# A change to a kernel

A Trainium2 kernel in raw Bass for eight cores. Each change is traced through the code before it is run; then its result is given, and at the end why.

## The inputs

From the reference program:

~~~python
D_MODEL = 1024
BATCH = 8
SEQ = 2048
DEPTH = 1
DEC_BATCH = 128
DEC_SEQ = 1
PAST_LEN = 16384
MIX_WIDTH = D_MODEL
MLSTM_WIDTH = MIX_WIDTH // 2
POOL_WIDTH = MIX_WIDTH - MLSTM_WIDTH
N_HEADS = 4
HEAD_DIM = MLSTM_WIDTH // N_HEADS
POOL_WINDOWS = (2, 4, 8, 16)
N_POOL_GROUPS = len(POOL_WINDOWS)
POOL_GROUP_DIM = POOL_WIDTH // N_POOL_GROUPS
POOL_BUF = max(POOL_WINDOWS) - 1
D_FF = 4 * D_MODEL
CHUNK = 64
EPS = 1e-6
IN_COLS = 4 * MLSTM_WIDTH + 2 * N_HEADS + POOL_WIDTH
def setup_inputs(seed: int = 0) -> dict:
    key = jax.random.key(seed)
    ks = jax.random.split(key, 24)
    nrm = jax.random.normal
    f32 = jnp.float32
    d = {}
    d['x_prompt'] = nrm(ks[0], (BATCH, SEQ, D_MODEL), f32)
    d['x_sample'] = nrm(ks[1], (DEC_BATCH, DEC_SEQ, D_MODEL), f32)
    d['c_prompt'] = nrm(ks[2], (BATCH, D_MODEL), f32)
    d['c_sample'] = nrm(ks[3], (DEC_BATCH, D_MODEL), f32)
    d['state_C'] = nrm(ks[4], (DEPTH, DEC_BATCH, N_HEADS, HEAD_DIM, HEAD_DIM), f32) * HEAD_DIM ** -0.5
    d['state_n'] = nrm(ks[5], (DEPTH, DEC_BATCH, N_HEADS, HEAD_DIM), f32) * 0.5
    d['state_m'] = nrm(ks[6], (DEPTH, DEC_BATCH, N_HEADS), f32)
    d['state_pool'] = nrm(ks[7], (DEPTH, DEC_BATCH, POOL_BUF, POOL_WIDTH), f32)
    d['w_ada'] = nrm(ks[8], (DEPTH, D_MODEL, 6 * D_MODEL), f32) * D_MODEL ** -0.5
    d['b_ada'] = nrm(ks[9], (DEPTH, 6 * D_MODEL), f32) * 0.02
    d['g_pre1'] = 1.0 + 0.05 * nrm(ks[10], (DEPTH, D_MODEL), f32)
    d['g_post1'] = 1.0 + 0.05 * nrm(ks[11], (DEPTH, D_MODEL), f32)
    d['w_in'] = nrm(ks[12], (DEPTH, D_MODEL, IN_COLS), f32) * D_MODEL ** -0.5
    d['b_ig'] = 0.1 * nrm(ks[13], (DEPTH, N_HEADS), f32)
    d['b_fg'] = jnp.linspace(3.0, 6.0, N_HEADS, dtype=f32)[None, :] + 0.1 * nrm(ks[14], (DEPTH, N_HEADS), f32)
    d['g_head'] = 1.0 + 0.05 * nrm(ks[15], (DEPTH, HEAD_DIM), f32)
    d['w_pool'] = nrm(ks[16], (DEPTH, N_POOL_GROUPS, POOL_GROUP_DIM, POOL_GROUP_DIM), f32) * POOL_GROUP_DIM ** -0.5
    d['pool_scale'] = 0.5 + 0.1 * nrm(ks[17], (DEPTH, POOL_WIDTH), f32)
    d['w_out'] = nrm(ks[18], (DEPTH, MIX_WIDTH, D_MODEL), f32) * MIX_WIDTH ** -0.5
    d['g_pre2'] = 1.0 + 0.05 * nrm(ks[19], (DEPTH, D_MODEL), f32)
    d['g_post2'] = 1.0 + 0.05 * nrm(ks[20], (DEPTH, D_MODEL), f32)
    d['w_up'] = nrm(ks[21], (DEPTH, D_MODEL, D_FF), f32) * D_MODEL ** -0.5
    d['w_down'] = nrm(ks[22], (DEPTH, D_FF, D_MODEL), f32) * D_FF ** -0.5
    return d
~~~

## The kernel

This version passes the check below. Parts that the changes do not touch are left out, as marked.

~~~python
import contextlib
import numpy as np
import concourse.bass as bass
import concourse.mybir as mybir
from concourse.bass_utils import run_bass_kernel_spmd
F32 = mybir.dt.float32
BF16 = mybir.dt.bfloat16
AF = mybir.ActivationFunctionType
ALU = mybir.AluOpType
AX = mybir.AxisListType
NCORES = 8
D = 1024
SEQ = 2048
NS = 16
NM = NS + 1
# ... lines 16 to 22 left out
MODS = [2, 3, 0, 1, 4, 5, 6, 7, 8, 9, 10, 11]
MODPOS = {t: n for n, t in enumerate(MODS)}
MI = {0: 0, 1: 1, 3: 2, 4: 3}
# ... lines 26 to 34 stand in the diff
    "dve_sample": ("s_ig", "s_fg", "s_g", "s_m", "s_w0", "s_wa0", "s_t", "s_qk", "s_d", "swk", "n0s", "qwT", "abd", "abcs", "tv",
                   "qCs", "tn", "s_ss", "tp", "hTs_p"),
    "act_sample": ("vb", "s_f", "s_wa", "s_e", "s_r", "s_og", "hTs_h", "zs"),
    "act_norm": ("hTa", "sq", "rs"),
    "act_mix": ("W", "wL", "q", "k", "v", "og", "u", "fge", "fgl", "aexp", "mcar", "ns", "Cbf", "hrs", "hh", "pout", "enm"),
    "pe_mix": ("P_ST", "P_KT", "P_NUM", "P_CU", "P_HH", "P_WP", "P_GT", "P_ptr"),
    "pe_z": ("P_XT", "P_G", "P_Q", "P_K", "P_V", "P_O", "P_U", "P_M", "P_MX", "P_silT"),
# ... lines 42 to 56 left out
    def up(self, name, *key, by=1):
        group = GROUP_OF.get(name, name)
        self.now[group] = self.now.get(group, 0) + by
        self.table[(name,) + key] = self.now[group]
        return self.sem(name), by
    def at(self, name, *key):
        if self.final:
            return self.sem(name), self.table[(name,) + key]
        return name, 0
# ... lines 66 to 74 left out
    def wait_ge(self, sem, value):
        if self.seen.get(sem.name, 0) < value:
            self.seen[sem.name] = value
            self.e.wait_ge(sem, value)
def build_nc():
# ... lines 80 to 98 left out
    muscr = nc.dram_tensor("muscr", [2, 4, 512], F32, kind="Internal").ap()
    x1scr = nc.dram_tensor("x1scr", [SEQ, D], F32, kind="Internal").ap()
    x1s_scr = nc.dram_tensor("x1s_scr", [NS, D], F32, kind="Internal").ap()
    gscr = nc.dram_tensor("gscr", [2, NM, D], F32, kind="Internal").ap()
    with contextlib.ExitStack() as st:
        C = Counts(nc, st)
        up, at = C.up, C.at
        sb = lambda name, shape, dt=F32: st.enter_context(nc.sbuf_tensor(name, shape, dt))
# ... lines 107 to 110 left out
        fv = lambda off, n: area32[:, off // 4:off // 4 + n]
# ... lines 112 to 115 left out
        uext = fv(49280, 4 * 272).rearrange("p (g t) -> p g t", g=4)
        sgt = fv(53632, 512)
        wt = [fv(55680 + 1088 * i, 272) for i in range(2)]
# ... lines 119 to 125 stand in the diff
        o = 65536 + 16384
        nsb = fv(o, 1032).rearrange("p (j h c) -> p j h c", j=2, h=4); o += 4128
        mixT = hv(o, 8 * TT).rearrange("p (k t) -> p k t", k=8); o += 4096
        yrow = fv(o, D); o += 4096
        vtok = [hv(o + 2064 * i, 2 * 516).rearrange("p (j h c) -> p j h c", j=2, h=4) for i in range(2)]; o += 4128
        sg = [hv(o + 2048 * i, 2 * 512).rearrange("p (j c) -> p j c", j=2) for i in range(2)]; o += 4096
        mua = fv(o, 4 * 512).rearrange("p (h w t) -> p h w t", h=4, w=2); o += 8192
        Wt = [fv(o + 2048 * j, 512).rearrange("p (h t) -> p h t", h=4) for j in range(2)]
        Wt2 = fv(o, 1024); o += 4096
        kw = [hv(o + 1024 * j, 512).rearrange("p (h t) -> p h t", h=4) for j in range(2)]; o += 2048
        SR = o
        wada = [fv(SR + 16384 * i, 4096).rearrange("p (k n) -> p k n", k=8) for i in range(2)]
        zs = fv(SR, ZCOLS)[0:NS, :]
        xs_row = fv(SR, D)[0:NS, :]
        n0s = fv(SR + 10272, 512)[0:NS, :]
        tAs = fv(SR + 12320, 512); tBs = fv(SR + 14368, 512)
        GAs = fv(SR + 12320, D)[0:NS, :]
        qTs = fv(SR + 16416, 64).rearrange("p (h b) -> p h b", h=4)
        wkTs = fv(SR + 16672, 64).rearrange("p (h b) -> p h b", h=4)
        qwTs = fv(SR + 16416, 128)
        qCs = fv(SR + 16928, 64)
        abcs = fv(SR + 17184, 64).rearrange("p (b h) -> p b h", h=4)
        hist = fv(SR + 17440, 26 * NS)
        vb = hv(SR + 19104, 512)[0:NS, :]
        xs = fv(SR + 20128, D)[0:NS, :]
        C0s = [fv(SR + 24224 + 2048 * i, 512).rearrange("p (h e) -> p h e", h=4) for i in range(4)]
        o = SR + 32768
        XR = [fv(o + 4096 * s, D) for s in range(4)]; o += 16384
        RS = [fv(o + 4096 * s, D) for s in range(4)]; o += 16384
        SPARE = fv(o, D)
# ... lines 156 to 162 stand in the diff
        GA = fv(o, D); o += 4096
        assert o == AREA
        Wup = hv(0, 32768).rearrange("p (b k n) -> p b k n", b=8, k=8)
# ... lines 166 to 172 left out
        modall = sb("modall", [128, 4, 8, NM])
        modT = [modall[:, i, :, :] for i in range(4)]
        Cst = sb("Cst", [128, 4, 129]); Cbf = sb("Cbf", [128, 4, 129], BF16)
        ident = sb("ident", [128, 128]); identb = sb("identb", [128, 128], BF16)
        mbig = sb("mbig", [128, 128])
        wpool_b = sb("wpool_b", [128, 4, 128], BF16); pscol = sb("pscol", [128, 4]); ghcol = sb("ghcol", [128, 1])
        invcnt = sb("invcnt", [128, 4, 16]); wfix = sb("wfix", [128, 16])
        epsc = sb("epsc", [128, 1]); onec = sb("onec", [128, 1])
# ... lines 181 to 186 left out
        baT = sb("baT", [128, 48]); gT = sb("gT", [128, 16])
# ... lines 188 to 203 left out
        def bank(name, *key, evicts=(), fixed=None):
# ... lines 205 to 211 left out
            held[b] = evicts
            if (b in (4, 6)) and fixed is not None:
                held[b + 1] = evicts
            return banks[b], before
        def bank_of(name, *key):
            return banks[place[(name,) + key]]
# ... lines 218 to 222 left out
        def pe(e, w):
            def take(name, *key, evicts, fixed=None):
                bk, before = bank(name, *key, evicts=evicts, fixed=fixed)
                for s in before:
                    w.wait_ge(*at(*s))
                return bk
            def mod(t):
                n = MODPOS[t]
# ... lines 231 to 246 stand in the diff
                    bk = take("P_XT", i, kp, evicts=((("hTa" if kp % 2 else "hTd"), i, kp),))
                    w.wait_ge(*at("xn", i, 1))
                    for kk in range(2):
                        k = 2 * kp + kk
                        for r in range(2):
                            ins = e.transpose(out=bk[:, kk * TT + r * 128:kk * TT + (r + 1) * 128], in_=XR[slot(i, r)][:, k * 128:(k + 1) * 128], identity=ident[:, :])
# ... lines 253 to 255 left out
            def zf(name, i, a, col, evict):
                bk = take(name, i, a, evicts=(evict,))
# ... lines 258 to 263 left out
            def zt(name, i, j, col, evict):
                bk = take(name, i, j, evicts=(evict,))
# ... lines 266 to 306 left out
            def ktr(c):
# ... lines 308 to 310 left out
                w.wait_ge(*at("identb")); w.wait_ge(*at("k", i, 1))
# ... lines 312 to 314 left out
            def num(c):
                i, j = c // 2, c % 2
                take("P_NUM", c, evicts=(("ns", c),), fixed=4)
                w.wait_ge(*at("qa", c)); w.wait_ge(*at("STb", c)); w.wait_ge(*at("v", i, j)); w.wait_ge(*at("vtok1"))
                w.wait_ge(*(at("Cbf0") if c == 0 else at("Cbf", c - 1)))
# ... lines 320 to 564 left out
        def act(e, w):
# ... lines 566 to 583 left out
            def aff(i):
                w.wait_ge(*at("modx", 1, 1)); w.wait_ge(*at("modx", 3, 2))
                for kp in (1, 3):
                    w.wait_ge(*at("P_XT", i, kp))
                    for kk in range(2):
                        k = 2 * kp + kk
                        e.activation(out=hT[:, k, :], in_=two(bank_of("P_XT", i, kp))[:, kk, :], func=AF.Identity,
                                     scale=modT[1][:, k, NS:NM], bias=modT[0][:, k, NS:NM]).then_inc(*up("hTa", i, kp))
# ... lines 592 to 598 left out
            def gates(i):
                w.wait_ge(*at("P_G", i)); w.wait_ge(*at("gb1"))
                if i > 0:
                    w.wait_ge(*at("P_GT", i - 1))
                e.activation(out=Ug[:, :], in_=bank_of("P_G", i)[0:4, TT:2 * TT], func=AF.Exp, scale=-1.0, bias=gb[:, 1:2]).then_inc(*up("fge", i))
                w.wait_ge(*at("fge", i)); w.wait_ge(*at("onec"))
                e.activation(out=Ug[:, :], in_=Ug[:, :], func=AF.Ln, bias=onec[0:4, :]).then_inc(*up("fgl", i))
            def decay(i):
                w.wait_ge(*at("mscan", i)); w.wait_ge(*at("cinit"))
# ... lines 608 to 624 left out
            def vv(i, j):
                w.wait_ge(*at("P_V", i, j))
                if i < 2:
                    w.wait_ge(*at("vtok1"))
                else:
                    w.wait_ge(*at("P_CU", 2 * (i - 2) + 1)); w.wait_ge(*at("P_NUM", 2 * (i - 2) + 1))
                e.activation(out=vtok[i % 2][:, j, :, 0:128], in_=bank_of("P_V", i, j).rearrange("p (h c) -> p h c", h=4), func=AF.Copy).then_inc(*up("v", i, j))
            def oo(i, j):
# ... lines 633 to 636 left out
                e.activation(out=sgt, in_=bank_of("P_O", i, j), func=AF.Exp, scale=-1.0).then_inc(*up("og", i, j, 0))
                w.wait_ge(*at("og", i, j, 0)); w.wait_ge(*at("onec"))
                e.activation(out=sgt, in_=sgt, func=AF.Ln, bias=onec[:, :]).then_inc(*up("og", i, j, 1))
# ... lines 640 to 643 left out
            def uu(i, a):
                w.wait_ge(*at("P_U", i, a))
                w.wait_ge(*(at("halo", i) if i else at("halo0")))
                e.activation(out=uext[:, 2 * a:2 * a + 2, 16:272], in_=two(bank_of("P_U", i, a)), func=AF.Copy).then_inc(*up("u", i, a))
# ... lines 648 to 698 left out
            def aff2(t):
                w.wait_ge(*at("modx", 7, 1)); w.wait_ge(*at("modx", 9, 2))
                if t >= 2:
                    w.wait_ge(*at("P_UP", t - 2, 15))
                for kp in (1, 3):
                    w.wait_ge(*at("P_XT2", t, kp))
                    for kk in range(2):
                        k = 2 * kp + kk
                        e.activation(out=hn2T[t % 2][:, k, :], in_=two(bank_of("P_XT2", t, kp))[:, kk, :], func=AF.Identity,
                                     scale=modT[3][:, k, NS:NM], bias=modT[2][:, k, NS:NM]).then_inc(*up("hTa", "m", t, kp))
            def relu(t, u):
                w.wait_ge(*at("P_UP", t, u))
                n = t * 16 + u
                if n >= 3:
# ... lines 713 to 719 stand in the diff
            def post(key, kname, Pn, col):
                for half in range(2):
                    w.wait_ge(*at(kname, *key, half))
                    square(smx[0:Pn, col + half:col + half + 1], bank_of(kname, *key, half)[0:Pn, :], Pn, 512, "m" if kname == "P_DN" else "ms", *key, half)
# ... lines 724 to 731 left out
            def s_in():
                w.wait_ge(*at("ldxs"))
                s_norm("x", xs)
                for q in range(6):
                    ncol = 512 if q < 5 else ZCOLS - 2560
                    w.wait_ge(*at("P_zs", q))
                    e.activation(out=zs[:, q * 512:q * 512 + ncol], in_=bank_of("P_zs", q)[0:NS, 0:ncol], func=AF.Copy).then_inc(*up("zs", q))
                e.activation(out=vb, in_=zs[:, CV:CV + 512], func=AF.Copy).then_inc(*up("vb"))
            def s_gates():
# ... lines 741 to 743 left out
                e.activation(out=S(20, 24), in_=S(20, 24), func=AF.Ln, bias=onec[0:NS, :]).then_inc(*up("s_f", 1))
# ... lines 745 to 747 left out
            def s_sig():
# ... lines 749 to 751 left out
                e.activation(out=tBs[0:NS, :], in_=tBs[0:NS, :], func=AF.Ln, bias=onec[0:NS, :]).then_inc(*up("s_og", 1))
# ... lines 753 to 772 left out
            e.activation(out=sil, in_=call, func=AF.Exp, scale=-1.0).then_inc(*up("silexp"))
# ... lines 774 to 846 left out
            for t in range(NTILE):
# ... lines 848 to 850 left out
                if t == 1:
                    w.wait_ge(*at("P_UPs")); w.wait_ge(*at("sqf_p", 1, 15)); w.wait_ge(*at("sqf_d", 1, 14))
                    e.activation(out=rt[0], in_=bank_of("P_UPs"), func=AF.Relu).then_inc(*up("relu", "s"))
# ... lines 854 to 857 left out
                    aff2(t + 1)
                post((t, 1), "P_DN", 128, 56)
                if t == 1:
# ... lines 861 to 885 stand in the diff
                    w.wait_ge(*at("modx", t, 0)); w.wait_ge(*at("gT"))
                    e.tensor_scalar(out=dst, in0=dst, scalar1=1.0, scalar2=None, op0=ALU.add).then_inc(*up("modx", t, 1))
                    w.wait_ge(*at("modx", t, 1))
                    e.tensor_tensor(out=dst, in0=dst, in1=gT[:, g0:g0 + 4].unsqueeze(2).to_broadcast([128, 4, NM]), op=ALU.mult).then_inc(*up("modx", t, 2))
                else:
                    C.table[("modx", t, 1)] = C.table[("modx", t, 0)]
            def pn(i):
                w.wait_ge(*at("rs", "x", i, 1))
# ... lines 894 to 897 left out
            def aff(i):
                w.wait_ge(*at("modx", 1, 1)); w.wait_ge(*at("modx", 3, 2))
                for kp in (0, 2):
                    w.wait_ge(*at("P_XT", i, kp))
                    for kk in range(2):
                        k = 2 * kp + kk
                        e.tensor_scalar(out=hT[:, k, :], in0=two(bank_of("P_XT", i, kp))[:, kk, :], scalar1=modT[1][:, k, NS:NM],
                                        scalar2=modT[0][:, k, NS:NM], op0=ALU.mult, op1=ALU.add).then_inc(*up("hTd", i, kp))
            def gates(i):
                w.wait_ge(*at("fgl", i)); w.wait_ge(*at("onec")); w.wait_ge(*at("cinit"))
# ... lines 908 to 910 left out
                e.tensor_tensor_scan(out=negB[:, :], data0=one, data1=Ug[:, :], initial=carry[:, 1:2], op0=ALU.mult, op1=ALU.add).then_inc(*up("nscan", i))
                w.wait_ge(*at("nscan", i)); w.wait_ge(*at("gb0"))
                e.scalar_tensor_tensor(out=Ug[:, :], in0=bank_of("P_G", i)[0:4, 0:TT], scalar=gb[:, 0:1], in1=negB[:, :], op0=ALU.add, op1=ALU.add).then_inc(*up("Uig", i))
# ... lines 914 to 920 left out
            def cols(i):
# ... lines 922 to 924 left out
                e.tensor_copy(out=ucol[i % 2][:, :, :, :].rearrange("p j w h -> p (j w h)"), in_=bank_of("P_GT", i)[:, 0:16]).then_inc(*up("ucol", i))
# ... lines 926 to 944 left out
            def state(c):
# ... lines 946 to 949 left out
                else:
                    w.wait_ge(*at("Cst0"))
                for h in range(4):
                    e.scalar_tensor_tensor(out=Cst[:, h, :], in0=Cst[:, h, :], scalar=mua[:, h, 1, j * 128 + 127:j * 128 + 128],
                                           in1=cuv[:, h, 0:129], op0=ALU.mult, op1=ALU.add).then_inc(*up("Cst", c, h))
            def heads(i):
# ... lines 956 to 958 left out
                e.tensor_reduce(out=smx[:, 16:24], in_=Wt2.rearrange("p (a c) -> p a c", a=8), axis=AX.X, op=ALU.add).then_inc(*up("hss", i))
# ... lines 960 to 969 left out
                e.scalar_tensor_tensor(out=s8, in0=smx[:, 16:24], scalar=1.0 / 128, in1=s8, op0=ALU.mult, op1=ALU.add).then_inc(*up("hd", i, 3))
# ... lines 971 to 974 left out
            def pooled(i, g):
# ... lines 976 to 982 left out
                if i == 0:
                    w.wait_ge(*at("invcnt"))
                    if g > 0:
                        w.wait_ge(*at("pooled", i, g - 1))
                    e.tensor_tensor(out=wfix[:, :], in0=fin[:, 16:32], in1=invcnt[:, g, :], op=ALU.mult).then_inc(*up("pooled", i, g, "f"))
                    w.wait_ge(*at("pooled", i, g, "f"))
                    e.tensor_tensor(out=pooledT[:, g, 0:16], in0=wfix[:, :], in1=uext[:, g, 16:32], op=ALU.subtract).then_inc(*up("pooled", i, g))
            def yo(i, r):
# ... lines 991 to 994 left out
                e.tensor_tensor(out=smx[:, 44 + r:45 + r], in0=smx[:, c:c + 1], in1=smx[:, c + 1:c + 2], op=ALU.add).then_inc(*up("ss", "y", i, r))
                w.wait_ge(*at("rs", "y", i, r, 1))
# ... lines 997 to 1002 left out
            def pn2(t):
                w.wait_ge(*at("rs", "xm", t, 1))
                for r in range(2):
                    e.tensor_scalar(out=XR[2 + r], in0=XR[2 + r], scalar1=smx[:, 50 + r:51 + r], scalar2=None, op0=ALU.mult).then_inc(*up("xn", "m", t, r))
            def aff2(t):
                w.wait_ge(*at("modx", 7, 1)); w.wait_ge(*at("modx", 9, 2))
                if t >= 2:
                    w.wait_ge(*at("P_UP", t - 2, 15))
                for kp in (0, 2):
                    w.wait_ge(*at("P_XT2", t, kp))
                    for kk in range(2):
                        k = 2 * kp + kk
                        e.tensor_scalar(out=hn2T[t % 2][:, k, :], in0=two(bank_of("P_XT2", t, kp))[:, kk, :], scalar1=modT[3][:, k, NS:NM],
                                        scalar2=modT[2][:, k, NS:NM], op0=ALU.mult, op1=ALU.add).then_inc(*up("hTd", "m", t, kp))
# ... lines 1017 to 1024 left out
            def post(key, kname, Pn, col, n, ga, tag):
                yr = YR[n % 2][0:Pn, :]
                for half in range(2):
# ... lines 1028 to 1032 left out
                    e.tensor_tensor(out=yr[:, half * 512:(half + 1) * 512], in0=bank_of(kname, *key, half)[0:Pn, :], in1=ga[0:Pn, half * 512:(half + 1) * 512],
                                    op=ALU.mult).then_inc(*up("yg", *tag, half))
                w.wait_ge(*at("sq", *tag, 1))
                e.tensor_tensor(out=smx[0:Pn, col + 2:col + 3], in0=smx[0:Pn, col:col + 1], in1=smx[0:Pn, col + 1:col + 2], op=ALU.add).then_inc(*up("ss", *tag))
                w.wait_ge(*at("rs", *tag, 1)); w.wait_ge(*at("yg", *tag, 1)); w.wait_ge(*at(f"ldr{n % 2}", "m", n))
                e.scalar_tensor_tensor(out=yr, in0=yr, scalar=smx[0:Pn, col + 2:col + 3], in1=RES[n % 2][0:Pn, :],
                                       op0=ALU.mult, op1=ALU.add).then_inc(*up("y", n))
            def tail():
                w.wait_ge(*at("P_ptr")); w.wait_ge(*at("modx", 11, 0))
                e.tensor_copy(out=ptmp, in_=bank_of("P_ptr")[0:15, :]).then_inc(*up("ptr"))
                e.tensor_scalar(out=mfin[:, :], in0=negB[:, TT - 1:TT], scalar1=-1.0, scalar2=None, op0=ALU.mult).then_inc(*up("mfin"))
            def s_norm(tag):
                w.wait_ge(*at("sq", "s" + tag, 1))
                e.tensor_tensor(out=S(66, 67), in0=S(64, 65), in1=S(65, 66), op=ALU.add).then_inc(*up("ss", "s" + tag))
            def s_affine(which, ps_name):
                tv = tAs[:, 0:128].rearrange("p (k m) -> p k m", k=8)
                w.wait_ge(*at(ps_name))
                e.tensor_tensor(out=tv, in0=bank_of(ps_name)[:, 0:128].rearrange("p (k m) -> p k m", k=8), in1=modT[2 * which + 1][:, :, 0:NS],
                                op=ALU.mult).then_inc(*(up("hTs_m") if which == 0 else up("hTs_m", 2)))
                w.wait_ge(*(at("hTs_m") if which == 0 else at("hTs_m", 2)))
# ... lines 1053 to 1059 stand in the diff
                zq, zk = zs[:, CQ:CQ + 512], zs[:, CK:CK + 512]
                gates = zs[:, CIG:CIG + 8]
                t512, tB = tAs[0:NS, :], tBs[0:NS, :]
                w.wait_ge(*at("zs", 5)); w.wait_ge(*at("s1")); w.wait_ge(*at("s2")); w.wait_ge(*at("hTs", 0))
                e.tensor_tensor(out=S(16, 20), in0=gates[:, 0:4], in1=S(56, 60), op=ALU.add).then_inc(*up("s_ig"))
                e.tensor_tensor(out=S(20, 24), in0=gates[:, 4:8], in1=S(60, 64), op=ALU.add).then_inc(*up("s_fg"))
                e.tensor_tensor(out=t512, in0=zq, in1=zk, op=ALU.mult).then_inc(*up("s_t", 0))
                w.wait_ge(*at("s_t", 0))
                e.tensor_reduce(out=S(40, 44), in_=v4(t512), axis=AX.X, op=ALU.add).then_inc(*up("s_t", 1))
# ... lines 1069 to 1078 left out
                e.tensor_reduce(out=S(44, 48), in_=v4(t512), axis=AX.X, op=ALU.add).then_inc(*up("s_d", 0))
# ... lines 1080 to 1084 left out
                w.wait_ge(*at("ident"))
# ... lines 1086 to 1090 left out
                e.tensor_tensor(out=S(44, 48), in0=S(44, 48), in1=S(40, 44), op=ALU.add).then_inc(*up("s_d", 2))
# ... lines 1092 to 1099 left out
                e.tensor_tensor(out=n0s, in0=n0s, in1=tB, op=ALU.add).then_inc(*up("n0s", 1))
            def s_small2():
                w.wait_ge(*at("P_tq"))
                e.tensor_copy(out=qwTs, in_=bank_of("P_tq")[:, 0:128]).then_inc(*up("qwT"))
                e.tensor_copy(out=uTs.rearrange("p g b -> p (g b)"), in_=bank_of("P_tq")[:, 128:192]).then_inc(*up("tp", "u"))
# ... lines 1105 to 1107 left out
                for g in range(4):
                    n = 2 ** (g + 1) - 1
                    e.tensor_reduce(out=tp[:, g, :], in_=hist[:, h0[g]:h0[g] + n * NS].rearrange("p (b r) -> p b r", b=NS), axis=AX.X,
                                    op=ALU.add).then_inc(*up("tp", "r", g))
                w.wait_ge(*at("tp", "r", 3))
                e.tensor_tensor(out=tp, in0=tp, in1=uTs, op=ALU.add).then_inc(*up("tp", "a"))
# ... lines 1114 to 1118 left out
                e.tensor_copy(out=abcs.rearrange("p b h -> p (b h)"), in_=bank_of("P_ab")[:, 0:64]).then_inc(*up("abcs"))
# ... lines 1120 to 1122 left out
            def s_c(b):
                w.wait_ge(*at("P_mv", b))
                e.tensor_copy(out=qCs.rearrange("p (h b) -> p h b", h=4)[:, :, b], in_=bank_of("P_mv", b)[:, 0:4]).then_inc(*up("qCs", b))
# ... lines 1126 to 1132 left out
            def s_num():
# ... lines 1134 to 1136 left out
                e.tensor_tensor(out=v4(tn), in0=v4(bank_of("P_tqc")[0:NS, :]), in1=bc4(S(32, 36)), op=ALU.mult).then_inc(*up("tn", 0))
# ... lines 1138 to 1140 left out
                e.tensor_tensor(out=tn, in0=tn, in1=zv, op=ALU.add).then_inc(*up("tn", 2))
# ... lines 1142 to 1144 left out
                e.tensor_reduce(out=S(48, 52), in_=v4(zv), axis=AX.X, op=ALU.add).then_inc(*up("s_ss", 1))
                w.wait_ge(*at("s_ss", 1))
                e.scalar_tensor_tensor(out=S(48, 52), in0=S(48, 52), scalar=1.0 / 128, in1=S(44, 48), op0=ALU.mult, op1=ALU.add).then_inc(*up("s_ss", 2))
# ... lines 1148 to 1150 left out
            def s_out():
                for half in range(2):
                    w.wait_ge(*at("P_Ys", half)); w.wait_ge(*at("sq", "s", half)); w.wait_ge(*at("ldgas")); w.wait_ge(*at("tn", 9))
                    e.tensor_tensor(out=xs_row[:, half * 512:(half + 1) * 512], in0=bank_of("P_Ys", half)[0:NS, :], in1=GAs[:, half * 512:(half + 1) * 512],
                                    op=ALU.mult).then_inc(*up("yg", "s", half))
                w.wait_ge(*at("sq", "s", 1))
                e.tensor_tensor(out=S(66, 67), in0=S(64, 65), in1=S(65, 66), op=ALU.add).then_inc(*up("ss", "s"))
                w.wait_ge(*at("rs", "s", 1)); w.wait_ge(*at("yg", "s", 1))
                e.scalar_tensor_tensor(out=xs, in0=xs_row, scalar=S(66, 67), in1=xs, op0=ALU.mult, op1=ALU.add).then_inc(*up("x1s"))
                s_norm("x1")
                w.wait_ge(*at("rs", "sx1", 1)); w.wait_ge(*at("x1s"))
# ... lines 1162 to 1167 stand in the diff
            e.tensor_scalar(out=sil, in0=sil, scalar1=1.0, scalar2=None, op0=ALU.add).then_inc(*up("sil1"))
            w.wait_ge(*at("sil1"))
            e.reciprocal(out=sil, in_=sil).then_inc(*up("sil2"))
# ... lines 1171 to 1177 stand in the diff
            pn(1)
            gates(0); cols(0)
            aff(1)
# ... lines 1181 to 1263 left out
        def pool(e, w):
            def weights(c):
                i, j = c // 2, c % 2
                w.wait_ge(*at("mub", i)); w.wait_ge(*at("ucol", i)); w.wait_ge(*at("mbig"))
# ... lines 1268 to 1272 left out
                e.tensor_tensor(out=Wt[j], in0=Wt[j], in1=mbig[:, :].unsqueeze(1).to_broadcast([128, 4, 128]), op=ALU.add).then_inc(*up("D1", c))
# ... lines 1274 to 1279 left out
            def windows(i, groups):
                w.wait_ge(*at("u", i, 1))
                for g in groups:
                    for s in range(g + 1):
                        sh = 2 ** s
                        b = (START[g] + s) % 2
                        if s == 0:
# ... lines 1287 to 1290 left out
                            e.tensor_tensor(out=wt[b][:, sh:272], in0=uext[:, g, sh:272], in1=uext[:, g, 0:272 - sh], op=ALU.add).then_inc(*up("win", i, g, s))
                        else:
# ... lines 1293 to 1295 left out
                            e.tensor_tensor(out=wt[b][:, 2 * sh - 1:272], in0=wt[1 - b][:, 2 * sh - 1:272], in1=wt[1 - b][:, sh - 1:272 - sh],
                                            op=ALU.add).then_inc(*up("win", i, g, s))
# ... lines 1298 to 1306 left out
            def x1(i, r):
                w.wait_ge(*at("yg", i, r, 1)); w.wait_ge(*at(f"ldr{slot(i, r)}", i))
                e.tensor_tensor(out=RS[slot(i, r)], in0=yrow, in1=RS[slot(i, r)], op=ALU.add).then_inc(*up("x1", i, r))
            def s_c(b):
# ... lines 1311 to 1314 left out
                e.tensor_tensor(out=Cb, in0=Cb, in1=v4(tAs), op=ALU.add).then_inc(*up("C1", b))
# ... lines 1316 to 1326 left out
            e.memset(ident[:, :], 1.0).then_inc(*up("ident0"))
            w.wait_ge(*at("ident0"))
            e.affine_select(out=ident[:, :], in_=ident[:, :], pattern=[[-1, 128]], compare_op=ALU.is_equal, fill=0.0, base=0,
                            channel_multiplier=1).then_inc(*up("ident"))
            w.wait_ge(*at("ident"))
            e.dma_start(out=Win[:, :, 0:1024], in_=w_in[:, :, 0:1024]).then_inc(*up("c_win0", by=16))
# ... lines 1333 to 1338 stand in the diff
                            channel_multiplier=-1).then_inc(*up("mbig"))
            e.memset(epsc[:, :], EPS).then_inc(*up("epsc"))
            e.memset(onec[:, :], 1.0).then_inc(*up("onec"))
            e.memset(carry[:, :], 0.0).then_inc(*up("cinit"))
            e.iota(invcnt[:, 0, :], [[1, 16]], base=1, channel_multiplier=0, allow_small_or_imprecise_dtypes=True).then_inc(*up("cnt", 0))
            w.wait_ge(*at("cnt", 0))
            for g in range(1, 4):
                e.tensor_copy(out=invcnt[:, g, :], in_=invcnt[:, 0, :]).then_inc(*up("cnt", g))
            w.wait_ge(*at("cnt", 3))
            for g in range(4):
                e.tensor_scalar(out=invcnt[:, g, :], in0=invcnt[:, g, :], scalar1=float(2 ** (g + 1)), scalar2=None, op0=ALU.min).then_inc(*up("cnt", 4 + g))
            e.memset(vtok[0], 1.0).then_inc(*up("vtok0"))
            e.memset(vtok[1], 1.0).then_inc(*up("vtok1"))
            e.memset(Cst[:, :, :], 0.0).then_inc(*up("Cst0"))
            e.memset(Cbf[:, :, :], 0.0).then_inc(*up("Cbf0"))
            e.memset(uext[:, :, 0:16], 0.0).then_inc(*up("halo0"))
# ... lines 1355 to 1390 left out
        def sp(e, w):
            def ada(n):
                t = MODS[n]
                if n >= 2:
                    w.wait_ge(*at("P_M", MODS[n - 2]))
# ... lines 1396 to 1409 stand in the diff
                for r in range(2):
                    s = slot(i, r)
                    e.dma_start(out=XR[s], in_=x_p[i * TT + r * 128:i * TT + (r + 1) * 128, :]).then_inc(*up(f"ldx{s}", i, by=16))
            def rload(i):
                for r in range(2):
# ... lines 1415 to 1417 left out
                    elif i == 1:
                        w.wait_ge(*at("P_silT"))
# ... lines 1420 to 1427 left out
                    w.wait_ge(*at(f"stx{slot(t, r)}", t))
                    e.dma_start(out=XR[2 + r], in_=x1scr[t * TT + r * 128:t * TT + (r + 1) * 128, :]).then_inc(*up(f"ldxp{r}", t, by=16))
            def cload(b):
# ... lines 1431 to 1437 stand in the diff
                e.dma_start(out=C_s[b].rearrange("h d e -> d h e"), in_=C0s[b % 7]).then_inc(*up(f"stC{b % 7}", b, by=16))
                if b >= 2 and b + 5 < NS:
                    cload(b + 5)
# ... lines 1441 to 1445 left out
            e.dma_start(out=baT[:, :], in_=baT_in[:, :]).then_inc(*up("baT", by=16))
# ... lines 1447 to 1457 left out
            for i in range(NTILE):
# ... lines 1459 to 1466 left out
                if i == 4:
                    w.wait_ge(*at("P_M", 11))
# ... lines 1469 to 1493 left out
                if i in (0, 3):
                    keep(5 if i == 0 else 11)
# ... lines 1496 to 1502 stand in the diff
                    e.dma_start(out=pool_s[:, 14, :], in_=zs[:, CU_:CU_ + 512]).then_inc(*up("o_ps1", by=16))
                    w.wait_ge(*at("s_m"))
# ... lines 1505 to 1507 left out
                if i == 6:
                    w.wait_ge(*at("tn", 9)); w.wait_ge(*at("P_th"))
                    e.dma_start(out=GAs, in_=gscr[0][0:NS, :]).then_inc(*up("ldgas", by=16))
                    w.wait_ge(*at("P_U", 7, 1)); w.wait_ge(*at("P_zs", 5))
                    for b in range(5):
                        w.wait_ge(*at(f"c_up{b}"))
# ... lines 1514 to 1520 stand in the diff
                w.wait_ge(*at(f"c_up{b}"))
                e.dma_start(out=Wup[:, b, :, :].rearrange("p k n -> p (k n)"), in_=wb_up[b]).then_inc(*up(f"ldup{b}", by=16))
# ... lines 1523 to 1531 left out
            e.dma_start(out=GA, in_=gscr[1][NS, :].partition_broadcast(128)).then_inc(*up("ldga2", by=16))
            w.wait_ge(*at("o_pool"))
            e.dma_start(out=GA2s, in_=gscr[1][0:NS, :]).then_inc(*up("ldga2s", by=16))
# ... lines 1535 to 1635 left out
~~~

## The check

Each version is built for the chip and then run in the instruction-level simulator with its race detector on. The run must end, and the outputs must be finite and agree with the reference within bounds. A version can fail by a data race, a semaphore race, a deadlock, NaN or inf, wrong values, a read of memory that it has not written, or a refusal by the build. The simulator fills memory that was never written with NaN and refuses most reads of bytes that still belong to an earlier tile.

## Change 1, to the kernel above

~~~diff
--- before.py
+++ after.py
@@ -26,9 +26,9 @@
 START, FINAL = [0, 1, 1, 0], [0, 0, 1, 1]
 ITER_MODS = {0: (4, 5), 1: (6, 7), 2: (8, 9), 3: (10, 11)}
 GROUPS = {
-    "pool_const": ("ident0", "ident", "identb", "mbig0", "mbig", "epsc", "onec", "Cst0", "Cbf0", "vtok0", "vtok1", "cnt", "halo0", "cinit"),
+    "pool_const": ("ident0", "ident", "identb", "mbig0", "mbig", "epsc", "onec", "Cst0", "Cbf0", "vtok0", "vtok1", "cnt", "halo0", "cinit", "siluz"),
     "pool_mix": ("qa", "D0", "D1", "hsq", "nsg", "win", "halo", "Ca", "C1", "x1"),
-    "dve_start": ("invcnt", "gb1", "sil1", "sil2", "sil", "siluT"),
+    "dve_start": ("invcnt", "gb1", "sil1", "sil2", "sil", "siluT", "sel"),
     "dve_norm": ("hTd", "xn", "hTs_m", "hTs", "xns", "ss", "yg", "y", "x1s"),
     "dve_mix": ("STb", "wL0", "kw", "Cst", "hss", "hd", "htok", "pooled", "nscan", "Uig", "mscan", "nbm", "ncar", "ucol", "ptr", "mfin"),
     "dve_mod": ("modt", "modx"),
@@ -119,7 +119,8 @@
         pooledT = hv(57856, 4 * TT).rearrange("p (g t) -> p g t", g=4)
         STb = [hv(59904 + 1024 * j, 512).rearrange("p (h t) -> p h t", h=4) for j in range(2)]
         qa = [hv(61952 + 1024 * j, 512).rearrange("p (h t) -> p h t", h=4) for j in range(2)]
-        siluT = fv(64000, 8 * NM).rearrange("p (k m) -> p k m", k=8)
+        siluT = fv(64000, 8 * 32).rearrange("p (k m) -> p k m", k=8)
+        sel = fv(65088, NM)
         abd = fv(64544, 64)[0:NS, :].rearrange("p (b h) -> p b h", h=4)
         uTs = fv(64800, 64).rearrange("p (g b) -> p g b", g=4)
         Wout = hv(65536, 8 * D).rearrange("p (k n) -> p k n", k=8)
@@ -156,7 +157,7 @@
         bb = [fv(o, 512)[0:NM, :], fv(o + 4096, 512)[0:NM, :]]
         gvb = [fv(o + 2048, 512)[0:NM, :], fv(o + 6144, 512)[0:NM, :]]
         o += 4096
-        modt = fv(o + 4096, 512)[0:NM, :]
+        modt = fv(o + 4096, 512)
         rt = [fv(o + 2048 * i, 512) for i in range(3)]
         C0s += [fv(o + 2048 * i, 512).rearrange("p (h e) -> p h e", h=4) for i in range(3)]
         o += 6144
@@ -231,16 +232,18 @@
                 wv = wada[n % 2]
                 bk = take("P_M", t, evicts=(("modt", t),))
                 w.wait_ge(*at("siluT")); w.wait_ge(*at(f"wl{n % 2}", n))
-                for k in range(8):
-                    ins = e.matmul(bk[0:NM, :], lhsT=siluT[:, k, :], rhs=wv[:, k, :], start=(k == 0), stop=(k == 7))
+                for kk in range(2):
+                    for j in range(4):
+                        ins = e.matmul(bk[32 * j:32 * j + 32, :], lhsT=siluT[:, 2 * j + kk, :], rhs=wv[:, 2 * j + kk, :], start=(kk == 0), stop=(kk == 1))
                 ins.then_inc(*up("P_M", t))
             def modx(t):
+                bk = take("P_MX", t, evicts=(("modx", t, 0),))
+                w.wait_ge(*at("modt", t)); w.wait_ge(*at("sel"))
                 if t // 2 in (2, 5):
-                    return
-                bk = take("P_MX", t, evicts=(("modx", t, 0),))
-                w.wait_ge(*at("modt", t))
-                for c in range(4):
-                    ins = e.transpose(out=bk[:, c * NM:(c + 1) * NM], in_=modt[:, c * 128:(c + 1) * 128], identity=ident[0:NM, 0:NM])
+                    ins = e.matmul(bk[0:NM, :], lhsT=sel, rhs=modt, start=True, stop=True)
+                else:
+                    for c in range(4):
+                        ins = e.matmul(bk[:, c * NM:(c + 1) * NM], lhsT=modt[:, c * 128:(c + 1) * 128], rhs=sel, start=True, stop=True)
                 ins.then_inc(*up("P_MX", t))
             def xt(i):
                 for kp in range(4):
@@ -713,7 +716,7 @@
                     pt, pu = (n - 3) // 16, (n - 3) % 16
                     w.wait_ge(*at("sqf_d" if pu % 2 == 0 else "sqf_p", pt, pu))
                 if n == 0:
-                    w.wait_ge(*at("gst", 11))
+                    w.wait_ge(*at("gst1", 11))
                 if n == 33:
                     w.wait_ge(*at("sqf_d", "s"))
                 e.activation(out=rt[n % 3], in_=bank_of("P_UP", t, u), func=AF.Relu).then_inc(*up("relu", t, u))
@@ -861,25 +864,22 @@
                     post((), "P_DNs", NS, 60)
         def dve(e, w):
             def mod(t):
+                if MODPOS[t] > 0:
+                    w.wait_ge(*at("P_MX", MODS[MODPOS[t] - 1]))
+                w.wait_ge(*at("P_M", t))
+                e.tensor_copy(out=modt, in_=bank_of("P_M", t)).then_inc(*up("modt", t))
+            def modx(t):
                 kind, half = t // 2, t % 2
-                if MODPOS[t] > 0:
-                    pt = MODS[MODPOS[t] - 1]
-                    w.wait_ge(*(at("gst", pt) if pt // 2 in (2, 5) else at("P_MX", pt)))
-                w.wait_ge(*at("P_M", t))
+                w.wait_ge(*at("P_MX", t))
                 if kind in (2, 5):
                     w.wait_ge(*at(f"bb{half}", t)); w.wait_ge(*at(f"gv{half}", t))
-                    e.tensor_tensor(out=modt, in0=bank_of("P_M", t)[0:NM, :], in1=bb[half], op=ALU.add).then_inc(*up("modt", t))
-                    w.wait_ge(*at("modt", t))
-                    e.tensor_tensor(out=modt, in0=modt, in1=gvb[half], op=ALU.mult).then_inc(*up("modx", t, 0))
-                else:
-                    e.tensor_copy(out=modt, in_=bank_of("P_M", t)[0:NM, :]).then_inc(*up("modt", t))
-            def modx(t):
-                kind, half = t // 2, t % 2
-                if kind in (2, 5):
+                    e.tensor_tensor(out=bb[half], in0=bank_of("P_MX", t)[0:NM, :], in1=bb[half], op=ALU.add).then_inc(*up("modx", t, "b"))
+                    w.wait_ge(*at("modx", t, "b"))
+                    e.tensor_tensor(out=bb[half], in0=bb[half], in1=gvb[half], op=ALU.mult).then_inc(*up("modx", t, 0))
                     return
                 dst = modT[MI[kind]][:, half * 4:(half + 1) * 4, :]
                 src = bank_of("P_MX", t)[:, 0:4 * NM].rearrange("p (c m) -> p c m", c=4)
-                w.wait_ge(*at("P_MX", t)); w.wait_ge(*at("baT"))
+                w.wait_ge(*at("baT"))
                 e.tensor_tensor(out=dst, in0=src, in1=baT[:, t * 4:(t + 1) * 4].unsqueeze(2).to_broadcast([128, 4, NM]), op=ALU.add).then_inc(*up("modx", t, 0))
                 if kind in (1, 4):
                     g0 = (0 if kind == 1 else 8) + half * 4
@@ -1053,7 +1053,7 @@
                 e.tensor_tensor(out=hT_s[:, :, :], in0=tv, in1=modT[2 * which][:, :, 0:NS], op=ALU.add).then_inc(*up("hTs", which))
             def s_in():
                 s_norm("x")
-                w.wait_ge(*at("rs", "sx", 1)); w.wait_ge(*at("gst", 11)); w.wait_ge(*at("P_M", 11))
+                w.wait_ge(*at("rs", "sx", 1)); w.wait_ge(*at("gst1", 11)); w.wait_ge(*at("P_M", 11))
                 e.tensor_scalar(out=xs_row, in0=xs, scalar1=S(66, 67), scalar2=None, op0=ALU.mult).then_inc(*up("xns", 0))
                 s_affine(0, "P_XTs")
             def s_small():
@@ -1162,6 +1162,12 @@
                 e.tensor_scalar(out=xs_row, in0=xs, scalar1=S(66, 67), scalar2=None, op0=ALU.mult).then_inc(*up("xns", 1))
             w.wait_ge(*at("cnt", 7))
             e.reciprocal(out=invcnt[:, :, :], in_=invcnt[:, :, :]).then_inc(*up("invcnt"))
+            w.wait_ge(*at("ident"))
+            e.tensor_tensor(out=sel, in0=ident[:, 0:NM], in1=ident[:, 32:32 + NM], op=ALU.add).then_inc(*up("sel", 0))
+            w.wait_ge(*at("sel", 0))
+            e.tensor_tensor(out=sel, in0=sel, in1=ident[:, 64:64 + NM], op=ALU.add).then_inc(*up("sel", 1))
+            w.wait_ge(*at("sel", 1))
+            e.tensor_tensor(out=sel, in0=sel, in1=ident[:, 96:96 + NM], op=ALU.add).then_inc(*up("sel"))
             w.wait_ge(*at("gbl"))
             e.tensor_scalar(out=gb[:, 1:2], in0=gb[:, 1:2], scalar1=-1.0, scalar2=None, op0=ALU.mult).then_inc(*up("gb1"))
             w.wait_ge(*at("silexp"))
@@ -1171,7 +1177,8 @@
             w.wait_ge(*at("sil2"))
             e.tensor_tensor(out=sil, in0=sil, in1=call, op=ALU.mult).then_inc(*up("sil"))
             w.wait_ge(*at("P_silT"))
-            e.tensor_copy(out=siluT, in_=bank_of("P_silT")[:, 0:8 * NM].rearrange("p (k m) -> p k m", k=8)).then_inc(*up("siluT"))
+            w.wait_ge(*at("siluz"))
+            e.tensor_copy(out=siluT[:, :, 0:NM], in_=bank_of("P_silT")[:, 0:8 * NM].rearrange("p (k m) -> p k m", k=8)).then_inc(*up("siluT"))
             pn(0)
             mod(2); modx(2); mod(3); modx(3); mod(0); modx(0); mod(1); modx(1)
             aff(0)
@@ -1333,6 +1340,7 @@
             e.dma_start(out=Win[:, :, 1024:2048], in_=w_in[:, :, 1024:2048]).then_inc(*up("c_win1", by=16))
             e.dma_start(out=Win[:, :, 2048:ZCOLS], in_=w_in[:, :, 2048:ZCOLS]).then_inc(*up("c_win2", by=16))
             e.tensor_copy(out=identb[:, :], in_=ident[:, :]).then_inc(*up("identb"))
+            e.memset(siluT, 0.0).then_inc(*up("siluz"))
             e.memset(mbig[:, :], 0.0).then_inc(*up("mbig0"))
             w.wait_ge(*at("mbig0"))
             e.affine_select(out=mbig[:, :], in_=mbig[:, :], pattern=[[1, 128]], compare_op=ALU.is_ge, fill=1.0e30, base=0,
@@ -1396,14 +1404,14 @@
                 e.dma_start(out=wada[n % 2].rearrange("p k n -> p (k n)"), in_=w_ada[t]).then_inc(*up(f"wl{n % 2}", n, by=16))
             def gains(t):
                 if t >= 10:
-                    w.wait_ge(*at("modx", t - 6, 0))
+                    w.wait_ge(*at(f"gst{t % 2}", t - 6))
                 g, half = (0 if t < 6 else 1), t % 2
                 e.dma_start(out=bb[half], in_=b_ada[t * 512:(t + 1) * 512].partition_broadcast(NM)).then_inc(*up(f"bb{half}", t, by=16))
                 e.dma_start(out=gvb[half], in_=g_post[g, half * 512:(half + 1) * 512].partition_broadcast(NM)).then_inc(*up(f"gv{half}", t, by=16))
             def keep(t):
                 g, half = (0 if t < 6 else 1), t % 2
                 w.wait_ge(*at("modx", t, 0))
-                e.dma_start(out=gscr[g][:, half * 512:(half + 1) * 512], in_=modt).then_inc(*up("gst", t, by=16))
+                e.dma_start(out=gscr[g][:, half * 512:(half + 1) * 512], in_=bb[half]).then_inc(*up(f"gst{half}", t, by=16))
             def xload(i):
                 if i >= 2:
                     w.wait_ge(*at("P_XT", i - 2, 3))
@@ -1431,7 +1439,7 @@
                 if b >= 7:
                     w.wait_ge(*at(f"stC{b % 7}", b - 7))
                 elif b >= 4:
-                    w.wait_ge(*at("gst", 11))
+                    w.wait_ge(*at("gst1", 11))
                 e.dma_start(out=C0s[b % 7], in_=sC[b].rearrange("h d e -> d h e")).then_inc(*up(f"ldC{b % 7}", b, by=16))
             def s_c(b):
                 w.wait_ge(*at("C1", b))
@@ -1496,7 +1504,7 @@
                 if i == 0:
                     gains(10); gains(11)
                     for half in range(2):
-                        w.wait_ge(*at("gst", 4 + half))
+                        w.wait_ge(*at(f"gst{half}", 4 + half))
                         e.dma_start(out=GA[:, half * 512:(half + 1) * 512], in_=gscr[0][NS, half * 512:(half + 1) * 512].partition_broadcast(128)).then_inc(*up(f"ldga{half}", by=16))
                 if i == 5:
                     w.wait_ge(*at("zs", 5))
@@ -1514,7 +1522,7 @@
                         e.dma_start(out=Wup[:, b, :, :].rearrange("p k n -> p (k n)"), in_=wb_up[b]).then_inc(*up(f"ldup{b}", by=16))
                     w.wait_ge(*at("x1s"))
                     e.dma_start(out=x1s_scr[:, :], in_=xs).then_inc(*up("o_x1s", by=16))
-            w.wait_ge(*at("gst", 10)); w.wait_ge(*at("gst", 11)); w.wait_ge(*at("ptr"))
+            w.wait_ge(*at("gst0", 10)); w.wait_ge(*at("gst1", 11)); w.wait_ge(*at("ptr"))
             e.dma_start(out=pool_p[:, :], in_=ptmp).then_inc(*up("o_pool", by=16))
             w.wait_ge(*at("P_ptr")); w.wait_ge(*at("P_NUM", 15)); w.wait_ge(*at("P_WP", 7, 1)); w.wait_ge(*at("pooled", 7, 3))
             for b in range(5, 8):
~~~

### Trace

**Step 1. The hunks in order.**
- Groups: `siluz` joins `pool_const`, `sel` joins `dve_start`.
- Buffers: `siluT` becomes 8×32 floats at 64000; `sel` is 17 floats at 65088.
- `modt` grows from 17 to 128 partitions at the same bytes.
- PE `mod`: eight matmuls into four 32-partition quadrants. PE `modx`: matmuls against `sel`, and a `P_MX` bank also for kinds 2 and 5.
- ACT `relu`, DVE `s_in`, SP `cload`: `gst` 11 becomes `gst1` 11.
- DVE `mod`/`modx`: a plain copy to `modt`; the gain product is formed in `bb[half]`.
- DVE start: three adds build `sel`; `siluT` is copied into columns 0:17 after `siluz`.
- Pool: memset of `siluT`.
- SP: `gains` waits on `gst0`/`gst1`; `keep` stores `bb[half]` on `gst{half}`; the later waits are renamed.

**Step 2. Space.** `siluT` is 64000 to 65024 and `sel` 65088 to 65156; `qa` ends at 64000 and `Wout` begins at 65536. `siluT` now covers `abd` (64544 to 64800) and most of `uTs` (64800 to 65056). Can these be overwritten while PE still reads `siluT`? Both belong to the sample path on DVE, whose `s_in` holds `w.wait_ge(*at("P_M", 11))`, the last matmul on `siluT`. That closes it. `Wup` blocks 5 to 7 cover bytes from 40960 to 65536, and SP waits for `P_NUM` 15 and `P_WP` 7 first. PE matmuls complete in program order, and the mods run before the loop and in iterations 0 to 3.

**Step 3. Padding and first reads.** Columns 17 to 31 of `siluT` get zeros from the Pool memset. DVE waits `siluz` before its copy, and PE waits `siluT`, so PE is behind both. `sel` is built after `ident`, with a wait between each pair of adds, and PE waits for the last key. Partition p has a one in column m when p is m, 32+m, 64+m or 96+m, which is the sum over the four quadrants.

**Step 4. PSUM in `mod`.** With kk=0, j runs 0 to 3 with start set, writing partitions 0, 32, 64 and 96; kk=1 then accumulates. Does the start for j=1 destroy the group for j=0? The Trainium skill (PSUM) measures the clearing per bank and written quadrant, so four quadrants of one bank are independent. Every M is 32, so all 128 rows are written. The k slices are 2j+kk: 0,2,4,6 and then 1,3,5,7, each once. One increment sits on the last matmul; PE order covers the rest. Column positions up to 96 are legal by the TensorE page.

**Step 5. `modx` on PE.** For an ordinary t, four matmuls have lhsT [128,128] and rhs [128,17], giving 68 columns in one bank. Each start clears bits but not data, and nothing accumulates afterwards. For kinds 2 and 5, lhsT is [128,17] and the output [17,512] fills one bank. Shapes agree, and the sums are the same eight products per element in another order.

**Step 6. `modt` reuse and possible deadlock.** DVE `mod(5)` waits `P_MX` 4, PE `P_MX` 4 waits `modt` 4, and DVE gave that before. Mod 6 waits `P_MX` 5, which now exists. The PE call order in iterations is left out; 4 and 5 go through `ITER_MODS` as 6 and 7 do. `modx` 4 waits `bb0` and `gv0`, loads that SP issues without needing `P_MX`. No cycle is visible in the printed lines. The extra bank is evicted by ("modx", t, 0), behind the "b" instruction that reads the bank.

**Step 7. The split of `gst`.** Wait `gst0` 4 is 16 and `gst0` 10 is 32. Can store 10 help meet the first wait? `gains(10)` waits `gst0` 4 before the loads that store 10 depends on, so no. Half 1 is the same with `gst1`.

**Step 8. What the old `gst` 11 carried.** Formerly 11 was the fourth store on one semaphore, so its value (64) meant that stores 4, 5, 10 and 11 had all landed. Now `gst1` counts only stores 5 and 11. Two DMAs from one issuer have no completion order (DMA page). Which waiters used that? Let o be the offset of `SPARE`. Then `bb[0]` is o to o+2048, `gvb[0]` o+2048 to o+4096, `bb[1]` o+4096, `gvb[1]` o+6144 and `modt` o+8192. `rt[0..2]` and `C0s[4..6]` lie on the last three. Their guard `gst1` 11 covers the store from `bb[1]`, and through `modx` 11 also `P_MX` 11, the last read of `modt`. Those closings hold.

**Step 9. Who writes over `bb[0]`?** It lies on the first half of `SPARE = fv(o, D)`, since `o` does not advance between the two. Earlier its last use was DVE's read in `mod(10)`; now the DMA of `keep(10)` reads it. The only wait on `gst0` 10 is SP's `w.wait_ge(*at("gst0", 10)); w.wait_ge(*at("gst1", 11)); w.wait_ge(*at("ptr"))`. Any writer of `bb[0]` before that point needs some other order with the DMA.

**Step 10. `tail`.** DVE runs `w.wait_ge(*at("P_ptr")); w.wait_ge(*at("modx", 11, 0))` and then writes `ptmp`, [15, 512]. The definition of `ptmp` is left out. The wait on `modx` 11 makes sense only if `ptmp` lies on bytes that the gain computation used. It cannot well be `bb[1]`, `gvb[1]` or old `modt`: the last was being stored under `gst`, and all three belong to `C0s` with their own DMAs. That leaves the `SPARE` bytes. GA2s, [16, 1024], waits for `o_pool`, which fits it and `ptmp` sharing `SPARE`.

If `ptmp` takes the first 512 columns, it is rows 0 to 14 of `bb[0]`. DVE has seen `modx` 10 and `gst1` 11 but never `gst0` 10, and SP's wait comes only before the store of `ptmp`. So no wait on `gst0` 10 stands between the DMA read of `keep(10)` and the write of `ptmp`. If `ptmp` sat in `gvb[0]` instead, no conflict would exist, since no DMA reads `gvb`.

**Step 11. Weighing.** The arithmetic, quadrant accumulation, padding and `siluT` overlap close. The open place is `bb[0]` as a DMA source, whose count `gst0` 10 only SP waits for, against `tail`'s write, guarded by `modx` 11 0. By elapsed time the store would long have landed, so values would be right, yet a race detector needs an edge and no wait of DVE on `gst0` 10 is printed. The placement of `ptmp` is inferred, which leaves room for a pass. The forecast is a data race on `SPARE`.

Verdict before the run: it fails with a data race (chance of passing: 37 in 100).

### Result

The version passed the check.

## Why change 1 passed

A near version failed with a semaphore race:

~~~text
SemaphoreRace: SP (I-10270) waits for semaphore $161 gst >= 16, which can be met by SP (I-10265) (incremented it to 16) and also by SP (I-10269) (incremented it to 32): on hardware the wait may pass after either.
~~~

From that version to this one (the hunks that bear on the fault; 3 others are left out):

~~~diff
--- before.py
+++ after.py
@@ -1405,5 +1405,5 @@
             def gains(t):
                 if t >= 10:
-                    w.wait_ge(*at("gst", t - 6))
+                    w.wait_ge(*at(f"gst{t % 2}", t - 6))
                 g, half = (0 if t < 6 else 1), t % 2
                 e.dma_start(out=bb[half], in_=b_ada[t * 512:(t + 1) * 512].partition_broadcast(NM)).then_inc(*up(f"bb{half}", t, by=16))
@@ -1412,5 +1412,5 @@
                 g, half = (0 if t < 6 else 1), t % 2
                 w.wait_ge(*at("modx", t, 0))
-                e.dma_start(out=gscr[g][:, half * 512:(half + 1) * 512], in_=bb[half]).then_inc(*up("gst", t, by=16))
+                e.dma_start(out=gscr[g][:, half * 512:(half + 1) * 512], in_=bb[half]).then_inc(*up(f"gst{half}", t, by=16))
             def xload(i):
                 if i >= 2:
@@ -1505,5 +1505,5 @@
                     gains(10); gains(11)
                     for half in range(2):
-                        w.wait_ge(*at("gst", 4 + half))
+                        w.wait_ge(*at(f"gst{half}", 4 + half))
                         e.dma_start(out=GA[:, half * 512:(half + 1) * 512], in_=gscr[0][NS, half * 512:(half + 1) * 512].partition_broadcast(128)).then_inc(*up(f"ldga{half}", by=16))
                 if i == 5:
@@ -1523,5 +1523,5 @@
                     w.wait_ge(*at("x1s"))
                     e.dma_start(out=x1s_scr[:, :], in_=xs).then_inc(*up("o_x1s", by=16))
-            w.wait_ge(*at("gst", 10)); w.wait_ge(*at("gst", 11)); w.wait_ge(*at("ptr"))
+            w.wait_ge(*at("gst0", 10)); w.wait_ge(*at("gst1", 11)); w.wait_ge(*at("ptr"))
             e.dma_start(out=pool_p[:, :], in_=ptmp).then_inc(*up("o_pool", by=16))
             w.wait_ge(*at("P_ptr")); w.wait_ge(*at("P_NUM", 15)); w.wait_ge(*at("P_WP", 7, 1)); w.wait_ge(*at("pooled", 7, 3))
~~~

The easiest place to break was the completion of the gain stores. In the kernel before the change, `mod(5)` waited for `gst` 4 before rewriting the single `modt`. So `modx` 5, and with it `keep(5)`, followed the landing of store 4.

The change makes `bb[0]` and `bb[1]` the sources, and `mod(t)` now waits for `P_MX` and `P_M` but for no store. Stores 4 and 5 can therefore be in flight together.

With one `gst`, each store adds 16, and a wait for 16 can be met by either. The near version's message says exactly that: I-10265 or I-10269 can satisfy I-10270. That wait is likely `w.wait_ge(*at("gst", t - 6))` in `gains(10)`, the first one after `keep(5)`. The message gives the rule, and the Trainium skill's DMA page backs it: issue order is not completion order, and there should be one semaphore per slot in flight.

Here `.then_inc(*up(f"gst{half}", t, by=16))` gives each half its own count. On `gst0`, store 4 makes 16 and store 10 makes 32. `gains(10)` waits for 16 before it loads the `bb0` that `modx` 10 needs, and `keep(10)` waits for `modx` 10. `gst1` is the same for 5 and 11.

On a chip. No chip run of this version is shown, and a pass in the simulator leaves that open.

The trace in hindsight. Step 10 went wrong. It placed `ptmp` on `bb[0]` ("If `ptmp` takes the first 512 columns"), though that definition is not printed, and saw no order with the read of `keep(10)`, though DVE's `s_in` waits for `gst1` 11, the later store of `keep(11)` with the same 17 rows on the same queue. The same step noted that the `gvb[0]` half of `SPARE` is read by no DMA, so the printed lines supported a suspicion and no more. The clean run means the detector found no unordered overlap with the store of `keep(10)`; it does not show where `ptmp` lies.

What was printed and decisive was the chain `gst0` 4, `gains(10)`, `modx` 10, `keep(10)`. Step 7 followed it correctly but asked only about the two stores of one half, 4 against 10 and likewise 5 against 11. It never said why the split is needed: stores 4 and 5 lost the ordering that `mod(5)`'s wait on `gst` 4 had supplied. Step 6 recorded the new wait on `P_MX` 4 without noting that loss.

These numbers recount correctly: 64 for the old four stores, 16 and 32 per half, and `modt` at o+8192.

To carry over. When a DMA source goes from one buffer to two and the wait that kept its stores apart is removed, check that no intermediate count on a shared semaphore can be met by either store. Check too that each slot's next store is issued only behind a wait for its previous one.
